# A change to a kernel

A Trainium2 kernel in raw Bass. Each change is traced through the code before it is run; then its result is given, and at the end why.

## The inputs

From the reference program:

~~~python
D_MODEL = 1024
BATCH = 1
SEQ = 512
DEPTH = 1
CHUNK = 64
EPS = 1e-6
NEG_INF = -1e30
SSD_EXPAND = 2
D_SSD = SSD_EXPAND * D_MODEL
SSD_HEAD_DIM = 64
SSD_HEADS = D_SSD // SSD_HEAD_DIM
SSD_GROUPS = 4
SSD_STATE = 128
CONV_K = 4
CONV_DIM = D_SSD + 2 * SSD_GROUPS * SSD_STATE
ATTN_HEAD_DIM = 64
ATTN_HEADS = D_MODEL // ATTN_HEAD_DIM
ATTN_KV_HEADS = 4
ROPE_DIM = ATTN_HEAD_DIM // 4
ROPE_THETA = 500000.0
IDX_HEADS = 8
IDX_DIM = 64
DSA_MAX_TOPK = 256
QBLOCK = 128
IN_SIZES = (D_SSD, CONV_DIM, SSD_HEADS,
            ATTN_HEADS * ATTN_HEAD_DIM, ATTN_KV_HEADS * ATTN_HEAD_DIM, ATTN_KV_HEADS * ATTN_HEAD_DIM,
            IDX_HEADS * IDX_DIM, IDX_DIM, IDX_HEADS,
            D_MODEL, D_MODEL)
IN_DIM = sum(IN_SIZES)
PEER_HEADS = 8
PEER_TOPK = 16
N_KEYS = 128
N_EXPERTS = N_KEYS * N_KEYS
PEER_DKEY = 128
PEER_BLOCK = 128
kernel_name = "hybrid_ssd_dsa_peer_adaln_block"
~~~

The reference program's inputs, by name, type and shape:

~~~text
x: float32 [1, 512, 1024]
c: float32 [1, 1024]
positions: int32 [1, 512]
w_ada: float32 [1, 1024, 6144]
b_ada: float32 [1, 6144]
g_norm1: float32 [1, 1024]
g_norm2: float32 [1, 1024]
w_in: float32 [1, 1024, 9320]
conv_w: float32 [1, 4, 3072]
conv_b: float32 [1, 3072]
dt_bias: float32 [1, 32]
a_log: float32 [1, 32]
d_skip: float32 [1, 32]
g_ssd: float32 [1, 2048]
q_norm_g: float32 [1, 64]
k_norm_g: float32 [1, 64]
w_ssd_br: float32 [1, 2048, 1024]
w_attn_br: float32 [1, 1024, 1024]
w_out: float32 [1, 1024, 1024]
w_peer_q: float32 [1, 1024, 1024]
peer_subkeys: float32 [1, 8, 2, 128, 64]
peer_u: float32 [1, 16384, 1024]
peer_v: float32 [1, 16384, 1024]
~~~

## The kernel

This version passes the check below. Parts that the changes do not touch are left out, as marked.

~~~python
from contextlib import ExitStack
import numpy as np
import concourse.bass as bass
from concourse import mybir
P = 128
T, D = 512, 1024
NT, NK = T // P, D // P
CHUNK = 64
EPS = 1e-6
NEG = -1e30
SSD_H, SSD_P, SSD_G, SSD_N = 32, 64, 4, 128
D_SSD = SSD_H * SSD_P
NY = D_SSD // P
NX = (D_SSD + 2 * SSD_G * SSD_N) // P
CONV_K = 4
AH, KVH, DH = 16, 4, 64
IH = 8
# ... lines 18 to 20 left out
PH, PK, NKEYS = 8, 16, 128
C_Z, C_XBC, C_DT = 0, 2048, 5120
C_Q, C_K, C_QI, C_KI, C_G = 5152, 6176, 6688, 7200, 7272
NSMALL = SSD_H + 64 + IH
CW = 512
GT = 8
# ... lines 27 to 29 left out
NUP = NKEYS
# ... lines 31 to 41 left out
class Steps:
    def __init__(self, eng, sem):
        self.eng, self.sem, self.n, self.off = eng, sem, 0, 0
# ... lines 45 to 48 left out
    def wait(self):
        self.eng.wait_ge(self.sem, self.n + self.off)
    def enter(self, i, per):
        self.start, self.per, self.off = self.n, per, i * per
    def leave(self, count):
        assert self.n - self.start == self.per, (self.n - self.start, self.per)
        self.n, self.off = self.start + self.per * count, 0
class Section:
    def __init__(self, before, blocks, units):
        self.blocks, self.units = blocks, units
        self.u0 = before.u1 if before else 0
        self.b0 = before.b1 if before else 0
        self.p0 = before.p1 if before else 0
# ... lines 62 to 85 stand in the diff
        return nc.alloc_sbuf_tensor_at(name, shape, dt, offset=BASE + int(kb * KB))
    xT = at("xT", [P, NK, T], F, 0)
    hTh = at("hTh", [P, NK, T], R, 16)
    hTl = at("hTl", [P, NK, T], R, 32)
    raw = at("raw", [P, 4, 1024], F, 48)
    whi = at("whi", [P, 2, 1024], R, 64)
    wlo = at("wlo", [P, 2, 1024], R, 72)
# ... lines 93 to 99 left out
    ident = const("ident", [P, P])
    ones = const("ones", [P, P])
    tri = const("tri", [P, P])
# ... lines 103 to 105 left out
    cT = const("cT", [P, NK])
# ... lines 107 to 111 left out
    convw = const("convw", [P, NX, CONV_K])
    convb = const("convb", [P, NX])
# ... lines 114 to 123 left out
    dt = const("dt", [P, NT, SSD_H])
    acs = const("acs", [P, NT, SSD_H])
    eacs = const("eacs", [P, NT, SSD_H])
# ... lines 127 to 156 stand in the diff
    zer = at("zer", [P, T], F, R0 + 68)
    eqm = at("eqm", [P, T], F, R0 + 70)
    cum = at("cum", [P, T], F, R0 + 72)
    selm = at("selm", [P, T], F, R0 + 74)
    asm = at("asm", [P, 3, AH], F, R0 + 89)
    tk8 = at("tk8", [P, 16], F, R0 + 90)
# ... lines 163 to 173 left out
    ysq = at("ysq", [P, T], F, R0 + 104)
    ssm = at("ssm", [P, 6, SSD_H], F, R0 + 106)
    acsT = at("acsT", [SSD_H, T], F, R0 + 108)
# ... lines 177 to 215 left out
    acs_d = nc.dram_tensor("acs_scratch", (SSD_H, T), F, kind="Internal").ap()
# ... lines 217 to 219 left out
    with ctx:
        bank = [ctx.enter_context(nc.psum_tensor(f"bank{i}", [P, 512], F)) for i in range(8)]
        def sem(name):
            return ctx.enter_context(nc.semaphore(name))
# ... lines 224 to 226 left out
        ada_in = [sem(f"ada_in{i}") for i in range(4)]
        hi_done, lo_done, unit_used = sem("hi_done"), sem("lo_done"), sem("unit_used")
# ... lines 229 to 235 stand in the diff
        craw_full, conv_done, silu_done = sem("craw_full"), sem("conv_done"), sem("silu_done")
        stg_full, stg_out = sem("stg_full"), [sem(f"stg_out{k}") for k in range(2)]
# ... lines 238 to 240 left out
        tp_free, ix_done, rl_full = sem("tp_free"), sem("ix_done"), sem("rl_full")
        rl_used, s_done, neg_max = sem("rl_used"), sem("s_done"), sem("neg_max")
        exp_done, pt_done, pt_evac = sem("exp_done"), sem("pt_done"), sem("pt_evac")
        pv_done, o_ready, ot_done = sem("pv_done"), sem("o_ready"), sem("ot_done")
        attn_ready, dt_in, sp_exp = sem("attn_ready"), sem("dt_in"), sem("sp_exp")
        sp_ln, sp_relu, ad_done = sem("sp_ln"), sem("sp_relu"), sem("ad_done")
        acs_done, acs_cp, acsT_tp = sem("acs_done"), sem("acs_cp"), sem("acsT_tp")
        acsT_ready, acsd_out, seg_in = sem("acsT_ready"), sem("acsd_out"), sem("seg_in")
# ... lines 249 to 260 left out
        selT_done, oh_made, w_done = sem("selT_done"), sem("oh_made"), sem("w_done")
# ... lines 262 to 268 stand in the diff
        w_out = [sem(f"w_out{k}") for k in range(2)]
        spilled = [sem(f"spilled{k}") for k in range(2)]
        block = ctx.enter_context(nc.Block())
        def last_unit_waits(eng, s, b, j):
            if j == 1:
                if not (isinstance(b, int) and s.b0 + b == 0):
                    eng.wait_ge(acc_done, 4 * s.b0 + b * 4)
# ... lines 276 to 281 left out
        def first_units(sp):
            sp.dma_start(raw[:, 0, 0:2 * NSMALL].rearrange("p (a c) -> p a c", a=2),
                         A["w_small"][0:256, :].rearrange("(a p) c -> p a c", a=2)).then_inc(raw_full[0], 16)
        def expert_free(eng, n, r=0):
            if isinstance(r, int) and n + r < 2:
                if n + r == 0:
                    eng.wait_ge(unit_used, PQ.p1)
                else:
                    eng.wait_ge(acc_done, 4 * PQ.b1)
            else:
                eng.wait_ge(up_done, r + (n - 1))
        def down_free(eng, n, r=0):
            if isinstance(r, int) and n + r < 2:
                eng.wait_ge(up_done, NUP - 1 + n + r)
            else:
                eng.wait_ge(down_done, r + (n - 1))
        def picks_evac(i):
# ... lines 299 to 305 stand in the diff
            for b in range(2):
                if i:
                    pe.wait_ge(attn_ready, 2 * i)
# ... lines 309 to 319 left out
        def _(sp):
            sp.dma_start(cT[:], A["cT"]).then_inc(consts_in, 16)
            for t, n in ((bada, "b_ada"), (g1, "g1"), (g2, "g2"), (convb, "conv_b"), (gssd, "g_ssd"), (posi, "pos")):
                sp.dma_start(t[:], A[n]).then_inc(consts_in, 16)
            sp.dma_start(convw[:], A["conv_w"].rearrange("p (m k) -> p m k", k=CONV_K)).then_inc(consts_in, 16)
            for t, n in ((dtb, "dt_bias"), (alog, "a_log"), (dskip, "d_skip"), (qg, "q_g"), (kg, "k_g")):
                sp.dma_start(t[:], A[n].partition_broadcast(P)).then_inc(consts_in, 16)
            wa = A["w_ada"].rearrange("(k p) n -> k p n", p=P)
            for k in range(NK):
                if k >= 2:
                    sp.wait_ge(ada_v_used, k - 1)
# ... lines 331 to 347 stand in the diff
                return w[256 * j:256 * j + 256, c0:c0 + n].rearrange("(a p) c -> p a c", a=2)
            w_in = A["w_in"]
            for j in range(1, 4):
                load(unit_src(A["w_small"], 0, NSMALL, j), SMALL, 0, j)
# ... lines 352 to 360 stand in the diff
                return
            for s, n in ((BR_S, "w_ssd_br"), (BR_A, "w_attn_br"), (OUT, "w_out"), (PQ, "w_peer_q")):
                cols = A[n].rearrange("(j a p) (b c) -> j p a b c", a=2, p=P, c=CW)
                with sp.Fori(0, s.blocks) as b:
                    for j in range(s.units):
# ... lines 366 to 372 stand in the diff
                    sp.dma_start(raw[:, j, :], four[j][0]).then_inc(raw_full[j], 16)
                with sp.Fori(1, NUP // 4) as c:
                    for j in range(4):
                        sp.wait_ge(split, c * 4 + (n0 + j - 3))
                        sp.dma_start(raw[:, j, :], four[j][bass.ds(c, 1)].rearrange("o p n -> p (o n)")
                                     ).then_inc(raw_full[j], 16)
            for m in range(NK):
                sp.wait_ge(out_made, m + 1)
# ... lines 381 to 383 left out
        def _(pool):
# ... lines 385 to 389 left out
            step.wait()
            step(pool.affine_select(out=ident[:], in_=ident[:], compare_op=ALU.not_equal, fill=1.0,
                                    base=0, pattern=[[-1, P]], channel_multiplier=1))
            step(pool.affine_select(out=tri[:], in_=tri[:], compare_op=ALU.is_ge, fill=0.0,
                                    base=0, pattern=[[1, P]], channel_multiplier=-1))
            step(pool.iota(iota[:], [[1, P]], base=0, channel_multiplier=0, allow_small_or_imprecise_dtypes=True))
# ... lines 396 to 434 stand in the diff
                pool.dma_start(seg[:], acs_d[:, i * P:(i + 1) * P].partition_broadcast(P)).then_inc(seg_in, 16)
# ... lines 436 to 481 left out
        def _(act):
            step = Steps(act, act_step)
            def hi(s, b, j):
                u = s.u0 + j + b * s.units
                act.wait_ge(raw_full[j % 4], 16 * (s.u0 // 4 + j // 4 + 1) + b * (4 * s.units))
                last_unit_waits(act, s, b, j)
                n = 2 * NSMALL if s is SMALL else 1024
                act.activation(whi[:, j % 2, 0:n], raw[:, j % 4, 0:n], ACT.Copy).then_inc(hi_done, 1)
            def hi_next(s, b, nxt, is_last):
                if is_last:
                    if nxt is not None:
                        hi(nxt, 0, 0)
                else:
                    hi(s, b + 1, 0)
# ... lines 496 to 505 left out
            for k in range(NK):
                act.wait_ge(h_made, k + 1)
                act.activation(hTh[:, k], hf[:, k], ACT.Copy).then_inc(h_hi, 1)
            def evac(s, b, t, dst, src, func=ACT.Copy, wait=True, free=True):
                if wait:
                    act.wait_ge(acc_done, 4 * s.b0 + t + 1 + b * 4)
                ins = act.activation(dst, src, func)
# ... lines 513 to 519 stand in the diff
            for t in range(NT):
                step(evac(SMALL, 0, t, dt[:, t], bank[t][:, 0:32], free=False))
                step(evac(SMALL, 0, t, qit[:, t, 512:576], bank[t][:, 32:96], wait=False, free=False))
                evac(SMALL, 0, t, wi[:, t], bank[t][:, 96:104], wait=False)
            for s, nxt in ((QI, KV), (KV, Q)):
# ... lines 525 to 527 left out
                for t in range(NT):
                    if s is QI:
                        evac(s, 0, t, qit[:, t, 0:512], bank[t][:])
                    else:
                        step(evac(s, 0, t, qk[:, t, 1024:1280], bank[t][:, 0:256], free=False))
                        evac(s, 0, t, vt[:, t], bank[t][:, 256:512], wait=False)
# ... lines 534 to 562 stand in the diff
                hi_next(s, b, nxt, is_last)
                if n >= 2:
                    act.wait_ge(stg_out[n % 2], 16 * (n // 2))
# ... lines 566 to 581 stand in the diff
            act.wait_ge(sp_ln, 1)
            act.activation(ysq[:, 256:384], ysq[:, 256:384], ACT.Ln).then_inc(sp_relu, 1)
            for n in range(17):
                dst = qT[:, n] if n < 8 else kT[:, n - 8] if n < 12 else qiT[:, n - 12] if n < 16 else kiT[:]
# ... lines 586 to 606 stand in the diff
                    act.activation(attnT[:, 4 * b:4 * b + 4, i * P:(i + 1) * P],
                                   bank[1 + b][:].rearrange("p (f t) -> p f t", f=4), ACT.Copy).then_inc(attn_ready, 1)
            for i in range(NT):
                nk = P * (i + 1)
                for h in range(AH):
# ... lines 612 to 617 left out
                    act.activation(pe_[:, n % 2, 0:nk], pm[:, n % 2, 0:nk], ACT.Exp, bias=asm[:, 0, h:h + 1],
                                   accum_out=asm[:, 1, h:h + 1]).then_inc(exp_done, 1)
# ... lines 620 to 625 stand in the diff
                act.wait_ge(b_done, i + 1)
                act.activation(btok[:].rearrange("p g n -> p (g n)"), bank[4][:], ACT.Copy).then_inc(b_copied, 1)
                act.wait_ge(alast_done, i + 1)
                step(act.activation(ssm[:, 1], ssm[:, 1], ACT.Exp))
                act.activation(ssm[:, 2], ssm[:, 0], ACT.Exp).then_inc(decay_done, 1)
                for g in range(SSD_G):
                    act.wait_ge(segmin_done, SSD_G * i + g + 1)
                    act.activation(seg[:, 8 * g:8 * g + 8], seg[:, 8 * g:8 * g + 8], ACT.Exp).then_inc(segexp_done, 1)
# ... lines 634 to 742 left out
            def gate_evac(c, n, first):
# ... lines 744 to 746 left out
                for q in range(2):
                    act.wait_ge(w_done, c * 16 + (2 * n + q + 1))
                    c0 = 8 * (n % 4) + 4 * q
# ... lines 750 to 786 left out
        def _(dve):
            step = Steps(dve, dve_step)
            def do(ins):
                step(ins)
                step.wait()
            def lo(s, b, j):
                dve.wait_ge(hi_done, s.u0 + j + 1 + b * s.units)
                n = 2 * NSMALL if s is SMALL else 1024
                dve.tensor_tensor(wlo[:, j % 2, 0:n], raw[:, j % 4, 0:n], whi[:, j % 2, 0:n].bitcast(F),
                                  ALU.subtract).then_inc(lo_done, 1)
            def lo_next(s, b, nxt, is_last):
                if is_last:
                    if nxt is not None:
                        lo(nxt, 0, 0)
                else:
                    lo(s, b + 1, 0)
# ... lines 803 to 837 left out
            for k in range(NK):
# ... lines 839 to 841 left out
                if k:
                    dve.wait_ge(h_hi, k)
                    dve.tensor_tensor(hTl[:, k - 1], hf[:, k - 1], hTh[:, k - 1].bitcast(F), ALU.subtract).then_inc(h_ready, 1)
# ... lines 845 to 901 stand in the diff
            do(dve.tensor_reduce(ssq, prep[:].rearrange("p t (h d) -> p t h d", d=DH), AX.X, ALU.add))
            dve.tensor_scalar(rms[:, 0, 0:80], rms[:, 0, 0:80], 1.0 / DH, EPS, ALU.mult, ALU.add).then_inc(qk_ms, 1)
            dtv = dt[:]
            u_, v_, w_, r_ = (ysq[:, 128 * n:128 * n + 128].rearrange("p (t h) -> p t h", h=SSD_H) for n in range(4))
# ... lines 906 to 918 left out
            for x4, nh in ((q4, 20), (qi4, 9)):
# ... lines 920 to 928 left out
                step.wait()
                for t in range(NT):
                    t1, t2 = x4[:, t, :, 0:ROT], x4[:, t, :, ROT:2 * ROT]
                    s4 = [pv[:, (4 * t + k) * 160:(4 * t + k) * 160 + nh * ROT].rearrange("p (h r) -> p h r", r=ROT) for k in range(4)]
# ... lines 933 to 939 stand in the diff
                step(dve.tensor_copy(kidup[:, :, e, :], qi4[:, :, IH]))
            step.wait()
            dve.sem_inc(prep_done, 1)
            do(dve.tensor_tensor(dtv, dtv, dtb[:].unsqueeze(1).to_broadcast([P, NT, SSD_H]), ALU.add))
# ... lines 944 to 956 left out
            dve.scalar_tensor_tensor(v_, dtv, -1.0, alog[:].unsqueeze(1).to_broadcast([P, NT, SSD_H]), ALU.mult,
                                     ALU.mult).then_inc(ad_done, 1)
            dve.wait_ge(tp_done, 17)
# ... lines 960 to 993 stand in the diff
                do(dve.tensor_tensor(selm[:, 0:nk], selm[:, 0:nk], cum[:, 0:nk], ALU.add))
                do(dve.tensor_scalar(m, selm[:, 0:nk], -1.0, -NEG, ALU.add, ALU.mult))
            def pt_copy(n):
                i = n // AH
                nk = P * (i + 1)
# ... lines 999 to 1002 left out
            for i in range(NT):
                nk = P * (i + 1)
# ... lines 1005 to 1023 left out
                for b in range(2):
                    dve.tensor_tensor(otok[:, 512 * b:512 * b + 512].rearrange("p (h d) -> p h d", d=DH),
                                      bank[7 if b == 0 else 3][:].rearrange("p (h d) -> p h d", d=DH),
# ... lines 1027 to 1035 stand in the diff
            for i in range(NT):
                dve.wait_ge(seg_in, 16 * (i + 1))
                do(dve.tensor_copy(ssm[:, 0], seg[:, :, P - 1]))
                dve.tensor_tensor(ssm[:, 1], ssm[:, 0], acs[:, i], ALU.subtract).then_inc(alast_done, 1)
# ... lines 1040 to 1278 left out
        def _(pe):
# ... lines 1280 to 1285 left out
            pe.wait_ge(ada_v_used, NK)
            for m in range(16):
                ins = pe.matmul(bank[4][:, m:m + 1], ada[:, m * P:(m + 1) * P], ones[:, 0:1], start=True, stop=True)
# ... lines 1289 to 1310 stand in the diff
                        if j == 0:
                            free_wait(s, b, t)
                        for a in range(2):
                            k = 2 * j + a
                            if rhs_wait and t == 0:
                                rhs_wait(k)
                            if token_major:
                                ht, lt = mh_[:, k, t * P:(t + 1) * P], ml_[:, k, t * P:(t + 1) * P]
                                three = ((ht, wh[:, a]), (ht, wl[:, a]), (lt, wh[:, a]))
                            else:
                                wht, wlt = wh[:, a, t * P:(t + 1) * P], wl[:, a, t * P:(t + 1) * P]
                                three = ((wht, mh_[:, k]), (wht, ml_[:, k]), (wlt, mh_[:, k]))
                            for q, (x, y) in enumerate(three):
                                ins = pe.matmul(bank[t][:, 0:ncols] if token_major else bank[t][:], x, y,
                                                start=(j == 0 and a == 0 and q == 0),
                                                stop=(j == s.units - 1 and a == 1 and q == 2))
                        if j == s.units - 1:
# ... lines 1328 to 1356 stand in the diff
                for t in range(NT):
                    src = qk[:, t, n * P:(n + 1) * P] if n < 8 else \
                        kdup[:, t, n - 8].rearrange("p e d -> p (e d)") if n < 12 else \
                        qit[:, t, (n - 12) * P:(n - 11) * P] if n < 16 else kidup[:, t].rearrange("p e d -> p (e d)")
# ... lines 1361 to 1381 stand in the diff
                if n >= 1:
# ... lines 1383 to 1386 left out
            def values(n):
# ... lines 1388 to 1393 left out
                for kt in range(i + 1):
# ... lines 1395 to 1401 stand in the diff
                    n = AH * i + h
# ... lines 1403 to 1405 left out
                    pe.matmul(bank[4 + n % 2][:, 0:nk], qT[o:o + 64, h // 2, i * P:(i + 1) * P],
                              kT[o:o + 64, h // (AH // KVH), 0:nk], start=True, stop=True).then_inc(s_done, 1)
# ... lines 1408 to 1415 left out
            weights_t(AH * NT - 1)
# ... lines 1417 to 1428 stand in the diff
                    for f in range(4):
                        ins = pe.transpose(bank[b][:, f * P:(f + 1) * P], xbc[:, 4 * b + f, cols], ident[:])
# ... lines 1431 to 1538 left out
            with pe.Fori(TAIL0, NUP, 4) as r:
                for n in range(4):
# ... lines 1541 to 1547 stand in the diff
                        pe.wait_ge(added, g * GT + (m - 1))
                    three_pass(bank[2 + m % 2], m % 2, lambda k: ach[:, par, k], lambda k: acl[:, par, k],
                               (lambda k: pe.wait_ge(act_ready, g * GT + (k + 1))) if m == 0 else None
# ... lines 1551 to 1558 left out
def lay_out(inp):
    a = {k: np.asarray(v) for k, v in inp.items()}
    col = lambda v: np.ascontiguousarray(v.reshape(-1, P).T)
    w_in = a["w_in"][0]
# ... lines 1563 to 1587 left out
~~~

## The check

Each version is built for the chip and then run in the instruction-level simulator with its race detector on. The run must end, and the outputs must be finite and agree with the reference within bounds. A version can fail by a data race, a semaphore race, a deadlock, NaN or inf, wrong values, a read of memory that it has not written, or a refusal by the build. The simulator fills memory that was never written with NaN and refuses most reads of bytes that still belong to an earlier tile.

## Change 1, to the kernel above

~~~diff
--- before.py
+++ after.py
@@ -62,24 +62,29 @@
         self.u1 = self.u0 + blocks * units
         self.b1 = self.b0 + blocks
         self.p1 = self.p0 + blocks * (units - 1)
+        self.l0 = self.u0
 def sections():
     small = Section(None, 1, 4)
     qi = Section(small, 1, 4)
     kv = Section(qi, 1, 4)
     q = Section(kv, 2, 4)
-    xbc = Section(q, 6, 4)
-    z = Section(xbc, 4, 4)
+    z = Section(q, 4, 4)
     gates = Section(z, 4, 4)
-    br_s = Section(gates, 2, 8)
+    xbc = Section(gates, 6, 4)
+    br_s = Section(xbc, 2, 8)
     br_a = Section(br_s, 2, 4)
     out = Section(br_a, 2, 4)
     pq = Section(out, 2, 4)
-    return small, qi, kv, q, xbc, z, gates, br_s, br_a, out, pq
+    for s in (xbc, br_s, br_a, out, pq):
+        s.l0 = s.u0 - (gates.u1 - z.u0)
+    return small, qi, kv, q, z, gates, xbc, br_s, br_a, out, pq
 def build(nc, A, stop=99):
     F, R, U32, I32 = mybir.dt.float32, mybir.dt.float32r, mybir.dt.uint32, mybir.dt.int32
     ALU, ACT, AX = mybir.AluOpType, mybir.ActivationFunctionType, mybir.AxisListType
-    SMALL, QI, KV, Q, XBC, Z, GATES, BR_S, BR_A, OUT, PQ = sections()
+    SMALL, QI, KV, Q, Z, GATES, XBC, BR_S, BR_A, OUT, PQ = sections()
     PU0 = PQ.u1
+    NMID = Z.blocks + GATES.blocks
+    PL0 = PU0 - 4 * NMID
     BASE = 16512
     KB = 1024
     def at(name, shape, dt, kb):
@@ -127,30 +132,31 @@
     wi = const("wi", [P, NT, IH])
     R0 = 88
     ada = at("ada", [P, 6 * D], F, R0)
-    adar = at("adar", [P, 4, 2048], F, R0 + 24)
+    adar = at("adar", [P, 2, 2048], F, R0 + 24)
+    adap = at("adap", [P, 2, 2048], F, R0 + 97)
     sq = at("sq", [P, NK, T], F, R0 + 56)
     hf = at("hf", [P, NK, T], F, R0 + 72)
     rms = at("rms", [P, 2, T], F, R0 + 88)
-    adat = at("adat", [P, 2048], F, R0 + 92)
+    adat = at("adat", [P, 2048], F, R0 + 40)
     xbc = at("xbc", [P, NX, T], F, R0)
     qk = at("qk", [P, NT, 1280], F, R0 + 48)
     qit = at("qit", [P, NT, 576], F, R0 + 68)
     vt = at("vt", [P, NT, 256], F, R0 + 77)
     craw = at("craw", [P, 4, T], F, R0 + 81)
     cacc = at("cacc", [P, 4, T], F, R0 + 89)
-    stg = at("stg", [P, 2, 4, CW], F, R0 + 97)
-    qT = at("qT", [P, 8, T], F, 16)
-    kT = at("kT", [P, 4, T], F, 32)
-    qiT = at("qiT", [P, 4, T], F, 40)
+    stg = at("stg", [P, 2, 4, CW], F, R0 + 32)
+    qT = at("qT", [P, 8, T], F, R0)
+    kT = at("kT", [P, 4, T], F, R0 + 16)
+    qiT = at("qiT", [P, 4, T], F, R0 + 24)
     kdup = at("kdup", [P, NT, KVH, 2, DH], F, R0 + 81)
     kidup = at("kidup", [P, NT, 2, DH], F, R0 + 89)
     kiT = at("kiT", [P, T], F, R0 + 91)
     prep = at("prep", [P, NT, 1280], F, R0 + 93)
-    score = at("score", [P, T], F, R0 + 93)
+    score = at("score", [P, NT - 1, T], F, R0 + 113)
     work = at("work", [P, T], F, R0 + 95)
     mb = at("mb", [P, 4, T], F, R0 + 97)
     rl = at("rl", [P, 4, T], F, R0 + 105)
-    pm = at("pm", [P, 2, T], F, R0 + 113)
+    pm = at("pm", [P, 2, T], F, R0 + 93)
     pe_ = at("pexp", [P, 2, T], F, R0 + 81)
     pts = at("pts", [P, 2, T], F, R0 + 85)
     otok = at("otok", [P, AH * DH], F, R0 + 64)
@@ -229,7 +235,7 @@
         acc_done, acc_free = sem("acc_done"), sem("acc_free")
         act_step, dve_step, pool_step, pe_step = sem("act_step"), sem("dve_step"), sem("pool_step"), sem("pe_step")
         consts_made = sem("consts_made")
-        cond_done, ada_v_used, ada_p_used = sem("cond_done"), sem("ada_v_used"), sem("ada_p_used")
+        cond_done, ada_v_used = sem("cond_done"), sem("ada_v_used")
         ada_ready, mod_done, mod_out = sem("ada_ready"), sem("mod_done"), sem("mod_out")
         sq_done, ssq_done, ms_done, rt_done = sem("sq_done"), sem("ssq_done"), sem("ms_done"), sem("rt_done")
         h_made, h_hi, h_ready = sem("h_made"), sem("h_hi"), sem("h_ready")
@@ -262,7 +268,7 @@
         w_evac, up_done, gelu_done = sem("w_evac"), sem("up_done"), sem("gelu_done")
         gated, act_hi, act_ready = sem("gated"), sem("act_hi"), sem("act_ready")
         down_done, added, gg_in = sem("down_done"), sem("added"), sem("gg_in")
-        up_split = sem("up_split")
+        up_split, mid_split = sem("up_split"), sem("mid_split")
         ain_in, ghl_hi = sem("ain_in"), sem("ghl_hi")
         out_made, out_done = sem("out_made"), sem("out_done")
         gate_in = [sem(f"gate_in{k}") for k in range(2)]
@@ -299,7 +305,7 @@
             nc.scalar.wait_ge(selT_tp, i + 1)
             nc.scalar.activation(selT[:, :, i * P:(i + 1) * P],
                                  bank[4][:, 0:3 * P].rearrange("p (a t) -> p a t", a=3), ACT.Copy).then_inc(selT_done, 1)
-        BR_S_free0 = BR_S.b0 - Z.blocks - GATES.blocks
+        BR_S_free0 = BR_S.b0 - NMID
         h_pair = (hTh, hTl)
         def out_t(pe, i):
             pe.wait_ge(o_ready, 2 * i + 2)
@@ -331,17 +337,17 @@
                 sp.dma_start(adar[:, k % 2], wa[k, :, 0:2048]).then_inc(ada_in[k % 2], 16)
                 if k == 1:
                     sp.dma_start(xT[:], A["xT"].rearrange("(k p) t -> p k t", p=P)).then_inc(x_in, 16)
-            for n in range(2 * NK):
-                k, c = n // 2, n % 2
-                if n >= 2:
-                    sp.wait_ge(ada_p_used, n - 1)
-                sp.dma_start(adar[:, 2 + c], wa[k, :, 2048 * (c + 1):2048 * (c + 2)]).then_inc(ada_in[2 + c], 16)
-                if n == 1:
-                    first_units(sp)
+            first_units(sp)
             def load(src, s, b, j):
-                u = s.u0 + j + b * s.units
-                if not (isinstance(u, int) and u < 4):
-                    sp.wait_ge(lo_done, u - 3)
+                if s is Z or s is GATES:
+                    if s is Z and isinstance(b, int):
+                        sp.wait_ge(lo_done, Z.l0 + j - 3)
+                    else:
+                        sp.wait_ge(mid_split, (0 if s is Z else 4 * Z.blocks) + j - 3 + b * 4)
+                elif s is XBC and isinstance(b, int):
+                    sp.wait_ge(mid_split, 4 * NMID + j - 3)
+                elif s is not SMALL:
+                    sp.wait_ge(lo_done, s.l0 + j - 3 + b * s.units)
                 sp.dma_start(raw[:, j % 4, 0:src_n(src)]
                              .rearrange("p (a c) -> p a c", a=2), src).then_inc(raw_full[j % 4], 16)
             def unit_src(w, c0, n, j):
@@ -352,9 +358,13 @@
             for s, c0 in ((QI, C_QI), (KV, C_K)):
                 for j in range(4):
                     load(unit_src(w_in, c0, CW, j), s, 0, j)
-            for s, c0 in ((Q, C_Q), (XBC, C_XBC), (Z, C_Z), (GATES, C_G)):
+            for s, c0 in ((Q, C_Q), (Z, C_Z), (GATES, C_G), (XBC, C_XBC)):
                 cols = w_in[:, c0:c0 + CW * s.blocks].rearrange("(j a p) (b c) -> j p a b c", a=2, p=P, c=CW)
-                with sp.Fori(0, s.blocks) as b:
+                peeled = s is Z or s is XBC
+                if peeled:
+                    for j in range(4):
+                        load(unit_src(w_in, c0, CW, j), s, 0, j)
+                with sp.Fori(1 if peeled else 0, s.blocks) as b:
                     for j in range(4):
                         load(cols[j][:, :, bass.ds(b, 1), :].rearrange("p a o c -> p a (o c)"), s, b, j)
             if stop <= 3:
@@ -366,7 +376,7 @@
                         load(cols[j][:, :, bass.ds(b, 1), :].rearrange("p a o c -> p a (o c)"), s, b, j)
             if stop <= 4:
                 return
-            for src, split, n0, last, n1 in ((A["U"], up_split, 0, lo_done, PU0), (A["V"], lo_done, PU0, up_split, NUP)):
+            for src, split, n0, last, n1 in ((A["U"], up_split, 0, lo_done, PL0), (A["V"], lo_done, PL0, up_split, NUP)):
                 four = src.rearrange("(c j) p n -> j c p n", j=4)
                 for j in range(4):
                     sp.wait_ge(last, n1 + j - 3)
@@ -396,39 +406,52 @@
             step(pool.iota(iota16[:], [[1, PK]], base=0, channel_multiplier=0, allow_small_or_imprecise_dtypes=True))
             step.wait()
             pool.sem_inc(consts_made, 1)
+            wa = A["w_ada"].rearrange("(k p) n -> k p n", p=P)
+            def load_ada(n):
+                k, c = n // 2, n % 2
+                pool.dma_start(adap[:, c], wa[k, :, 2048 * (c + 1):2048 * (c + 2)]).then_inc(ada_in[2 + c], 16)
+            load_ada(0)
+            load_ada(1)
             pool.wait_ge(cond_done, 1)
             for n in range(2 * NK):
                 k, c = n // 2, n % 2
                 dst = ada[:, 2048 * (c + 1):2048 * (c + 2)]
                 pool.wait_ge(ada_in[2 + c], 16 * (k + 1))
                 if k == 0:
-                    step(pool.tensor_scalar(dst, adar[:, 2 + c], cT[:, k:k + 1], 0.0, ALU.mult, ALU.add))
+                    step(pool.tensor_scalar(dst, adap[:, c], cT[:, k:k + 1], 0.0, ALU.mult, ALU.add))
                     step.wait()
-                    pool.sem_inc(ada_p_used, 1)
                 else:
                     if n > 2:
                         step.wait()
-                    step(pool.tensor_scalar(adat[:], adar[:, 2 + c], cT[:, k:k + 1], 0.0, ALU.mult, ALU.add))
+                    step(pool.tensor_scalar(adat[:], adap[:, c], cT[:, k:k + 1], 0.0, ALU.mult, ALU.add))
                     step.wait()
-                    pool.sem_inc(ada_p_used, 1)
                     step(pool.tensor_tensor(dst, dst, adat[:], ALU.add))
+                if n + 2 < 2 * NK:
+                    load_ada(n + 2)
             step.wait()
             pool.sem_inc(ada_ready, 1)
             zv = z_d.rearrange("t p (b c) -> p t b c", c=CW)
             gv = g_d.rearrange("(b m) p t -> b p m t", m=4)
-            for n in range(8):
+            def mid_lo(u):
+                if u < 4 * NMID:
+                    pool.wait_ge(hi_done, Z.u0 + u + 1)
+                    pool.tensor_tensor(wlo[:, u % 2], raw[:, u % 4], whi[:, u % 2].bitcast(F),
+                                       ALU.subtract).then_inc(mid_split, 1)
+            mid_lo(0)
+            for n in range(NMID):
+                for j in range(1, 5):
+                    mid_lo(4 * n + j)
                 pool.wait_ge(stg_full, 4 * n + 4)
                 pool.dma_start(zv[:, :, n, :] if n < 4 else gv[n - 4], stg[:, n % 2]).then_inc(stg_out[n % 2], 16)
+                if n == 1:
+                    pool.wait_ge(acsT_ready, 1)
+                    pool.dma_start(acs_d, acsT[:]).then_inc(acsd_out, 16)
             for k in range(2):
-                pool.wait_ge(stg_out[k], 16 * 4)
-            if stop <= 1:
-                return
-            pool.wait_ge(acsT_ready, 1)
-            pool.dma_start(acs_d, acsT[:]).then_inc(acsd_out, 16)
+                pool.wait_ge(stg_out[k], 16 * NMID // 2)
             pool.wait_ge(acsd_out, 16)
             if stop <= 2:
                 return
-            pool.wait_ge(attn_ready, 2 * NT)
+            pool.wait_ge(acc_done, 4 * XBC.b1)
             for i in range(NT):
                 if i:
                     pool.wait_ge(y_done, 8 * i)
@@ -513,7 +536,6 @@
                 if free:
                     ins.then_inc(acc_free, 1)
                 return ins
-            order = [SMALL, QI, KV, Q, XBC, Z, GATES]
             for j in range(1, 4):
                 hi(SMALL, 0, j)
             hi(QI, 0, 0)
@@ -534,29 +556,9 @@
             for b in range(2):
                 for j in range(1, 4):
                     hi(Q, b, j)
-                hi_next(Q, b, XBC, b == 1)
+                hi_next(Q, b, Z, b == 1)
                 for t in range(NT):
                     evac(Q, b, t, qk[:, t, 512 * b:512 * b + 512], bank[t][:])
-            def xbc_block(b, first, is_last):
-                for j in range(1, 4):
-                    hi(XBC, b, j)
-                hi_next(XBC, b, Z, is_last)
-                for t in range(4):
-                    act.wait_ge(acc_done, 4 * XBC.b0 + t + 1 + b * 4)
-                    if not first:
-                        act.wait_ge(conv_done, b * 4 + (t - 3))
-                    act.activation(craw[:, t], bank[t][:], ACT.Copy).then_inc(acc_free, 1)
-            def silus(b):
-                for t in range(4):
-                    act.wait_ge(conv_done, b * 4 + (t + 1))
-                    act.activation(xbc[:, bass.ds(b * 4 + t, 1), :], cacc[:, t:t + 1], ACT.Silu).then_inc(silu_done, 1)
-            xbc_block(0, True, False)
-            with act.Fori(1, XBC.blocks - 1) as b:
-                xbc_block(b, False, False)
-                silus(b - 1)
-            xbc_block(XBC.blocks - 1, False, True)
-            silus(XBC.blocks - 2)
-            silus(XBC.blocks - 1)
             def staged(s, b, func, n, is_last, nxt):
                 for j in range(1, 4):
                     hi(s, b, j)
@@ -566,16 +568,18 @@
                 for t in range(4):
                     act.wait_ge(acc_done, 4 * s.b0 + t + 1 + b * 4)
                     act.activation(stg[:, n % 2, t], bank[t][:], func).then_inc(stg_full, 1)
-            for s, func, n0, nxt in ((Z, ACT.Silu, 0, GATES), (GATES, ACT.Sigmoid, 4, BR_S)):
-                for b in range(4):
-                    staged(s, b, func, n0 + b, b == 3, nxt if not (stop <= 3 and s is GATES) else None)
-            if stop <= 1:
-                return
+            def mid_block(n):
+                if n < Z.blocks:
+                    staged(Z, n, ACT.Silu, n, n == Z.blocks - 1, GATES)
+                else:
+                    staged(GATES, n - Z.blocks, ACT.Sigmoid, n, n == NMID - 1, XBC)
             act.wait_ge(rope_arg, 2)
             act.activation(cosT[:], cosT[:], ACT.Sin).then_inc(rope_done, 1)
             act.activation(sinT[:], sinT[:], ACT.Sin).then_inc(rope_done, 1)
+            mid_block(0)
             act.wait_ge(qk_ms, 1)
             act.activation(rms[:, 1, 0:80], rms[:, 0, 0:80], ACT.Sqrt).then_inc(qk_rt, 1)
+            mid_block(1)
             act.wait_ge(dt_in, 1)
             step(act.activation(ysq[:, 0:128], ysq[:, 128:256], ACT.Exp, scale=-1.0))
             act.activation(alog[:], alog[:], ACT.Exp).then_inc(sp_exp, 1)
@@ -586,21 +590,22 @@
                 act.wait_ge(tp_done, n + 1)
                 act.activation(dst, bank[4 + n % 4][:], ACT.Copy).then_inc(tp_free, 1)
             act.wait_ge(acs_done, 1)
-            step(act.activation(acs[:].rearrange("p a b -> p (a b)"), bank[0][:, 0:128], ACT.Copy))
-            act.activation(eacs[:].rearrange("p a b -> p (a b)"), bank[0][:, 0:128], ACT.Exp).then_inc(acs_cp, 1)
+            step(act.activation(acs[:].rearrange("p a b -> p (a b)"), bank[4][:, 0:128], ACT.Copy))
+            act.activation(eacs[:].rearrange("p a b -> p (a b)"), bank[4][:, 0:128], ACT.Exp).then_inc(acs_cp, 1)
             act.wait_ge(acsT_tp, 1)
-            act.activation(acsT[:], bank[1][0:SSD_H, :], ACT.Copy).then_inc(acsT_ready, 1)
-            for i in range(NT):
+            act.activation(acsT[:], bank[5][0:SSD_H, :], ACT.Copy).then_inc(acsT_ready, 1)
+            act.wait_ge(acsd_out, 16)
+            for i in range(1, NT):
                 nk = P * (i + 1)
-                if i == 0:
-                    act.wait_ge(acsd_out, 16)
                 for h in range(IH):
-                    n = IH * i + h
+                    n = IH * (i - 1) + h
                     act.wait_ge(ix_done, n + 1)
                     if n >= 4:
                         act.wait_ge(rl_used, n - 3)
                     act.activation(rl[:, n % 4, 0:nk], bank[4 + n % 4][:, 0:nk], ACT.Relu,
                                    scale=DH ** -0.5).then_inc(rl_full, 1)
+            for n in range(2, NMID):
+                mid_block(n)
             def attn_out(i):
                 for b in range(2):
                     act.wait_ge(ot_done, 2 * i + b + 1)
@@ -620,6 +625,28 @@
                     if h == 1 and i:
                         attn_out(i - 1)
             attn_out(NT - 1)
+            def xbc_block(b, first, is_last):
+                for j in range(1, 4):
+                    hi(XBC, b, j)
+                hi_next(XBC, b, BR_S, is_last)
+                for t in range(4):
+                    act.wait_ge(acc_done, 4 * XBC.b0 + t + 1 + b * 4)
+                    if not first:
+                        act.wait_ge(conv_done, b * 4 + (t - 3))
+                    act.activation(craw[:, t], bank[t][:], ACT.Copy).then_inc(acc_free, 1)
+            def silus(b):
+                for t in range(4):
+                    act.wait_ge(conv_done, b * 4 + (t + 1))
+                    act.activation(xbc[:, bass.ds(b * 4 + t, 1), :], cacc[:, t:t + 1], ACT.Silu).then_inc(silu_done, 1)
+            for k in range(2):
+                act.wait_ge(stg_out[k], 16 * NMID // 2)
+            xbc_block(0, True, False)
+            with act.Fori(1, XBC.blocks - 1) as b:
+                xbc_block(b, False, False)
+                silus(b - 1)
+            xbc_block(XBC.blocks - 1, False, True)
+            silus(XBC.blocks - 2)
+            silus(XBC.blocks - 1)
             if stop <= 2:
                 return
             for i in range(NT):
@@ -845,57 +872,17 @@
             dve.wait_ge(h_hi, NK)
             dve.tensor_tensor(hTl[:, NK - 1], hf[:, NK - 1], hTh[:, NK - 1].bitcast(F), ALU.subtract).then_inc(h_ready, 1)
             lo(SMALL, 0, 0)
-            for s, nxt in ((SMALL, QI), (QI, KV), (KV, Q), (Q, XBC)):
+            for s, nxt in ((SMALL, QI), (QI, KV), (KV, Q), (Q, None)):
                 for b in range(s.blocks):
                     for j in range(1, 4):
                         lo(s, b, j)
                     lo_next(s, b, nxt, b == s.blocks - 1)
-                if s is SMALL:
+                if s is Q:
                     dve.wait_ge(mod_done, 2)
                     do(dve.tensor_tensor(mod[:, 16:48], bank[4][:, 16:48], bada[:, 16:48], ALU.add))
                     do(dve.scalar_tensor_tensor(a2[:], mod[:, 32:40], 1.0, g2[:], ALU.add, ALU.mult))
                     dve.sem_inc(mod_out, 1)
-            def conv(b, t, first):
-                m = b * 4 + t
-                cw = [convw[:].rearrange("p m k -> p (m k)")[:, bass.ds(m * CONV_K + k, 1)] for k in range(CONV_K)]
-                dve.wait_ge(acc_free, 4 * XBC.b0 + 1 + m)
-                if not first:
-                    dve.wait_ge(silu_done, m - 3)
-                do(dve.tensor_scalar(cacc[:, t], craw[:, t], cw[3], convb[:, bass.ds(m, 1)], ALU.mult, ALU.add))
-                for k in range(1, CONV_K):
-                    ins = dve.scalar_tensor_tensor(cacc[:, t, k:], craw[:, t, 0:T - k], cw[3 - k], cacc[:, t, k:],
-                                                   ALU.mult, ALU.add)
-                    if k < CONV_K - 1:
-                        do(ins)
-                    else:
-                        ins.then_inc(conv_done, 1)
-            for j in range(1, 4):
-                lo(XBC, 0, j)
-            lo(XBC, 1, 0)
-            def conv_block(b, is_last, first):
-                for j in range(1, 4):
-                    lo(XBC, b, j)
-                    conv(b - 1, j - 1, first)
-                lo_next(XBC, b, Z, is_last)
-                conv(b - 1, 3, first)
-            conv_block(1, False, True)
-            with dve.Fori(2, XBC.blocks - 1) as b:
-                step.enter(b - 2, 12)
-                conv_block(b, False, False)
-                step.leave(XBC.blocks - 3)
-            conv_block(XBC.blocks - 1, True, False)
-            for t in range(4):
-                conv(XBC.blocks - 1, t, False)
-            for s, nxt in ((Z, GATES), (GATES, BR_S)):
-                for b in range(4):
-                    for j in range(1, 4):
-                        lo(s, b, j)
-                    lo_next(s, b, nxt if not (stop <= 3 and s is GATES) else None, b == 3)
-            if stop <= 1:
-                return
-            dve.wait_ge(silu_done, NX)
-            for k in range(2):
-                dve.wait_ge(stg_out[k], 16 * 4)
+            dve.wait_ge(acc_free, 4 * Q.b1)
             q4 = qk[:].rearrange("p t (h d) -> p t h d", d=DH)
             do(dve.tensor_tensor(prep[:], qk[:], qk[:], ALU.mult))
             ssq = rms[:, 0, 0:80].rearrange("p (t h) -> p t h", h=20)
@@ -933,7 +920,6 @@
                     step(dve.tensor_tensor(t1, s4[0], s4[1], ALU.subtract))
                     step(dve.tensor_tensor(t2, s4[2], s4[3], ALU.add))
                 step.wait()
-            dve.wait_ge(silu_done, NX)
             for e in range(2):
                 for t in range(NT):
                     step(dve.tensor_copy(kdup[:, t, :, e, :], q4[:, t, AH:]))
@@ -960,34 +946,34 @@
             dve.wait_ge(acs_done, 1)
             do(dve.memset(zer[:], 0.0))
             do(dve.tensor_scalar(wi[:], wi[:], IH ** -0.5, None, ALU.mult))
-            for i in range(NT):
+            for i in range(1, NT):
                 nk = P * (i + 1)
+                sco = score[:, i - 1, 0:nk]
                 for h in range(IH):
-                    n = IH * i + h
+                    n = IH * (i - 1) + h
                     dve.wait_ge(rl_full, n + 1)
                     if h == 0:
-                        ins = dve.tensor_scalar(score[:, 0:nk], rl[:, n % 4, 0:nk], wi[:, i, h:h + 1], None, ALU.mult)
+                        ins = dve.tensor_scalar(sco, rl[:, n % 4, 0:nk], wi[:, i, h:h + 1], None, ALU.mult)
                     else:
                         dve.wait_ge(rl_used, n)
-                        ins = dve.scalar_tensor_tensor(score[:, 0:nk], rl[:, n % 4, 0:nk], wi[:, i, h:h + 1],
-                                                       score[:, 0:nk], ALU.mult, ALU.add)
+                        ins = dve.scalar_tensor_tensor(sco, rl[:, n % 4, 0:nk], wi[:, i, h:h + 1], sco, ALU.mult, ALU.add)
                     ins.then_inc(rl_used, 1)
-                dve.wait_ge(rl_used, IH * i + IH)
+            do(dve.memset(mb[:, 0, 0:P], 0.0))
+            do(dve.memset(mb[0:CHUNK, 0, CHUNK:P], NEG))
+            dve.wait_ge(rl_used, IH * (NT - 1))
+            for i in range(1, NT):
+                nk = P * (i + 1)
                 m = mb[:, i, 0:nk]
-                if i == 0:
-                    step(dve.memset(m, 0.0))
-                    step.wait()
-                    do(dve.memset(mb[0:CHUNK, 0, CHUNK:nk], NEG))
-                    continue
-                do(dve.memset(score[0:CHUNK, nk - CHUNK:nk], NEG))
+                sco = score[:, i - 1, 0:nk]
+                do(dve.memset(score[0:CHUNK, i - 1, nk - CHUNK:nk], NEG))
                 for r in range(TOPK // 8):
-                    src = score if r == 0 else work
-                    do(dve.max(tk8[:, 0:8], src[:, 0:nk]))
+                    src = sco if r == 0 else work[:, 0:nk]
+                    do(dve.max(tk8[:, 0:8], src))
                     if r < TOPK // 8 - 1:
-                        do(dve.match_replace(work[:, 0:nk], tk8[:, 0:8], src[:, 0:nk], -3e38))
-                do(dve.tensor_scalar(selm[:, 0:nk], score[:, 0:nk], tk8[:, 7:8], 0.0, ALU.is_gt, ALU.add,
+                        do(dve.match_replace(work[:, 0:nk], tk8[:, 0:8], src, -3e38))
+                do(dve.tensor_scalar(selm[:, 0:nk], sco, tk8[:, 7:8], 0.0, ALU.is_gt, ALU.add,
                                      accum_out=tk8[:, 8:9]))
-                do(dve.tensor_scalar(eqm[:, 0:nk], score[:, 0:nk], tk8[:, 7:8], None, ALU.is_equal))
+                do(dve.tensor_scalar(eqm[:, 0:nk], sco, tk8[:, 7:8], None, ALU.is_equal))
                 do(dve.tensor_tensor_scan(cum[:, 0:nk], eqm[:, 0:nk], zer[:, 0:nk], 0.0, ALU.add, ALU.add))
                 do(dve.tensor_scalar(tk8[:, 9:10], tk8[:, 8:9], -1.0, float(TOPK), ALU.mult, ALU.add))
                 do(dve.scalar_tensor_tensor(cum[:, 0:nk], cum[:, 0:nk], tk8[:, 9:10], eqm[:, 0:nk], ALU.is_le, ALU.mult))
@@ -1027,9 +1013,40 @@
                                       asm[:, 2, 8 * b:8 * b + 8].unsqueeze(2).to_broadcast([P, 8, DH]),
                                       ALU.mult).then_inc(o_ready, 1)
                 dve.wait_ge(o_ready, 2 * i + 2)
+            def conv(b, t, first):
+                m = b * 4 + t
+                cw = [convw[:].rearrange("p m k -> p (m k)")[:, bass.ds(m * CONV_K + k, 1)] for k in range(CONV_K)]
+                dve.wait_ge(acc_free, 4 * (XBC.b0 - NMID) + 1 + m)
+                if not first:
+                    dve.wait_ge(silu_done, m - 3)
+                do(dve.tensor_scalar(cacc[:, t], craw[:, t], cw[3], convb[:, bass.ds(m, 1)], ALU.mult, ALU.add))
+                for k in range(1, CONV_K):
+                    ins = dve.scalar_tensor_tensor(cacc[:, t, k:], craw[:, t, 0:T - k], cw[3 - k], cacc[:, t, k:],
+                                                   ALU.mult, ALU.add)
+                    if k < CONV_K - 1:
+                        do(ins)
+                    else:
+                        ins.then_inc(conv_done, 1)
+            for j in range(4):
+                lo(XBC, 0, j)
+            lo(XBC, 1, 0)
+            def conv_block(b, is_last, first):
+                for j in range(1, 4):
+                    lo(XBC, b, j)
+                    conv(b - 1, j - 1, first)
+                lo_next(XBC, b, BR_S, is_last)
+                conv(b - 1, 3, first)
+            conv_block(1, False, True)
+            with dve.Fori(2, XBC.blocks - 1) as b:
+                step.enter(b - 2, 12)
+                conv_block(b, False, False)
+                step.leave(XBC.blocks - 3)
+            conv_block(XBC.blocks - 1, True, False)
+            for t in range(4):
+                conv(XBC.blocks - 1, t, False)
             if stop <= 2:
                 return
-            dve.wait_ge(attn_ready, 2 * NT)
+            dve.wait_ge(silu_done, NX)
             do(dve.memset(st[:], 0.0))
             def bc(x, n=SSD_P):
                 return x.unsqueeze(2).to_broadcast([P, x.shape[1], n])
@@ -1289,22 +1306,24 @@
             ins.then_inc(mod_done, 1)
             def free_wait(s, b, t):
                 if s is Z or s is GATES:
-                    n = (0 if s is Z else 4)
-                    if s is Z and isinstance(b, int) and b == 0:
+                    if s is Z and b == 0:
                         pe.wait_ge(acc_free, 4 * (Z.b0 - 1) + t + 1)
                     else:
-                        pe.wait_ge(stg_full, 4 * (n - 1) + t + 1 + b * 4)
-                elif s is BR_S and b == 0:
-                    pe.wait_ge(stg_full, 28 + t + 1)
+                        pe.wait_ge(stg_full, 4 * (s.b0 - Z.b0 + b - 1) + t + 1)
+                elif s is XBC and isinstance(b, int):
+                    pe.wait_ge(attn_ready, 2 * NT)
                 else:
-                    base = s.b0 if s.b0 < Z.b0 else s.b0 - 8
+                    base = s.b0 if s.b0 < Z.b0 else s.b0 - NMID
                     n = 4 * (base - 1) + t + 1 + b * 4
                     if not (isinstance(n, int) and n <= 0):
                         pe.wait_ge(acc_free, n)
             def product(s, b, token_major, mov, ncols=CW, rhs_wait=None):
                 mh_, ml_ = mov
                 for j in range(s.units):
-                    pe.wait_ge(lo_done, s.u0 + j + 1 + b * s.units)
+                    if s is Z or s is GATES:
+                        pe.wait_ge(mid_split, 4 * (s.b0 - Z.b0 + b) + j + 1)
+                    else:
+                        pe.wait_ge(lo_done, s.l0 + j + 1 + b * s.units)
                     wh = whi[:, j % 2, 0:2 * ncols].rearrange("p (a c) -> p a c", a=2)
                     wl = wlo[:, j % 2, 0:2 * ncols].rearrange("p (a c) -> p a c", a=2)
                     for t in range(4):
@@ -1328,29 +1347,25 @@
                             ins.then_inc(acc_done, 1)
                     if j < s.units - 1:
                         ins.then_inc(unit_used, 1)
-            h = (hTh, hTl)
             pe.wait_ge(h_ready, NK)
-            product(SMALL, 0, True, h, NSMALL)
+            product(SMALL, 0, True, h_pair, NSMALL)
+            product(QI, 0, True, h_pair)
+            product(KV, 0, True, h_pair)
+            with pe.Fori(0, Q.blocks) as b:
+                product(Q, b, True, h_pair)
             pe.wait_ge(ada_ready, 1)
             for m in range(16, 48):
                 ins = pe.matmul(bank[4][:, m:m + 1], ada[:, m * P:(m + 1) * P], ones[:, 0:1], start=True, stop=True)
             ins.then_inc(mod_done, 1)
-            product(QI, 0, True, h)
-            product(KV, 0, True, h)
-            with pe.Fori(0, Q.blocks) as b:
-                product(Q, b, True, h)
-            with pe.Fori(0, XBC.blocks) as b:
-                product(XBC, b, False, h)
-            product(Z, 0, True, h)
-            with pe.Fori(1, Z.blocks) as b:
-                product(Z, b, True, h)
-            with pe.Fori(0, GATES.blocks) as b:
-                product(GATES, b, False, h)
-            if stop <= 1:
-                return
+            def mid_product(n):
+                if n < Z.blocks:
+                    product(Z, n, True, h_pair)
+                else:
+                    product(GATES, n - Z.blocks, False, h_pair)
+            mid_product(0)
+            mid_product(1)
             pe.wait_ge(prep_done, 1)
             pe.wait_ge(mod_out, 1)
-            pe.wait_ge(stg_full, 32)
             for n in range(17):
                 if n >= 4:
                     pe.wait_ge(tp_free, n - 3)
@@ -1361,21 +1376,24 @@
                     ins = pe.transpose(bank[4 + n % 4][:, t * P:(t + 1) * P], src, ident[:])
                 ins.then_inc(tp_done, 1)
             pe.wait_ge(ad_done, 1)
-            pe.matmul(bank[0][:, 0:P], tri[:], ysq[:, 128:256], start=True, stop=True).then_inc(acs_done, 1)
+            pe.wait_ge(tp_free, 17)
+            pe.matmul(bank[4][:, 0:P], tri[:], ysq[:, 128:256], start=True, stop=True).then_inc(acs_done, 1)
             pe.wait_ge(acs_cp, 1)
             for t in range(NT):
-                ins = pe.transpose(bank[1][0:SSD_H, t * P:(t + 1) * P], acs[:, t], ident[:])
+                ins = pe.transpose(bank[5][0:SSD_H, t * P:(t + 1) * P], acs[:, t], ident[:])
             ins.then_inc(acsT_tp, 1)
-            pe.wait_ge(tp_free, 17)
-            for i in range(NT):
+            pe.wait_ge(acsT_ready, 1)
+            for i in range(1, NT):
                 nk = P * (i + 1)
                 for h in range(IH):
-                    n = IH * i + h
+                    n = IH * (i - 1) + h
                     if n >= 4:
                         pe.wait_ge(rl_full, n - 3)
                     o = 64 * (h % 2)
                     pe.matmul(bank[4 + n % 4][:, 0:nk], qiT[o:o + 64, h // 2, i * P:(i + 1) * P], kiT[o:o + 64, 0:nk],
                               start=True, stop=True).then_inc(ix_done, 1)
+            for n in range(2, NMID):
+                mid_product(n)
             def weights_t(n):
                 i = n // AH
                 pe.wait_ge(exp_done, n + 1)
@@ -1395,7 +1413,8 @@
                     ins = pe.matmul(o, pts[:, n % 2, kt * P:(kt + 1) * P], vt[:, kt, g * DH:(g + 1) * DH],
                                     start=(kt == 0), stop=(kt == i))
                 ins.then_inc(pv_done, 1)
-            pe.wait_ge(rl_full, IH * NT)
+            pe.wait_ge(rl_full, IH * (NT - 1))
+            pe.wait_ge(stg_full, 4 * NMID)
             for i in range(NT):
                 nk = P * (i + 1)
                 for h in range(AH):
@@ -1417,12 +1436,15 @@
             values(AH * NT - 2)
             values(AH * NT - 1)
             out_t(pe, NT - 1)
+            product(XBC, 0, False, h_pair)
+            with pe.Fori(1, XBC.blocks) as b:
+                product(XBC, b, False, h_pair)
             if stop <= 2:
                 return
             for i in range(NT):
                 cols = slice(i * P, (i + 1) * P)
                 if i == 0:
-                    pe.wait_ge(attn_ready, 2 * NT)
+                    pe.wait_ge(silu_done, NX)
                 for b in range(4):
                     if i:
                         pe.wait_ge(y_done, 8 * i)
@@ -1541,7 +1563,7 @@
                     up_unit(n, r)
             def down_group(g, par, first):
                 for m in range(GT):
-                    pe.wait_ge(lo_done, g * GT + (PU0 + m + 1))
+                    pe.wait_ge(lo_done, g * GT + (PL0 + m + 1))
                     if first and m < 2:
                         pe.wait_ge(sc_full, 4 * NT)
                     else:
~~~

### Trace

**1. The diff in order.**
- `Section` and `sections()`: order becomes Q, Z, GATES, XBC, BR_S; new `l0` counts lo units without the Z and GATES units.
- Buffers: `adar` halves, `adap` is new; `adat`, `stg`, `qT`, `kT`, `qiT`, `pm` move; `score` becomes three rows.
- Semaphores: `ada_p_used` goes, `mid_split` comes.
- SP: `w_ada` columns above 2048 leave; `load` gets new waits; Z and XBC are peeled; U/V waits use `PL0`.
- Pool: loads `adap`, computes `wlo` for Z and GATES, sends `acs_d` in mid-loop, waits `acc_done` before `seg`.
- ACT: staged blocks interleave with the rope, dt and indexer work; XBC follows attention.
- DVE: the XBC and Z/GATES lo work leaves the front; scores of rows 1 to 3 come first, then selection; conv follows attention.
- PE: ada matmuls follow Q; mid products are split 2 + 6; acs uses banks 4 and 5; XBC follows attention; `down_group` uses `PL0`.

**2. Section numbers.** u0: SMALL 0, QI 4, KV 8, Q 12, Z 20, GATES 36, XBC 52, BR_S 76. b0: Z 5, GATES 9, XBC 13, BR_S 19. `l0`: XBC 20, BR_S 44. NMID = 8, and `PL0 = PU0 - 32`. Pool produces units 0 to 31: `mid_lo(0)`, then 4n+1 to 4n+4, with unit 32 refused by `if u < 4 * NMID`. DVE omits exactly 32 units, so 32 is the right subtraction.

**3. Can `load` overwrite a live `raw` slot?** Z, b=0, j=0 waits `lo_done` 17, so unit 16 is finished. Z, b=3, j=0 waits `mid_split` 9, so mid unit 8 is finished. GATES, b=0, j=0 waits 16-3 = 13, so unit 12 is finished. XBC peeled j=3 waits 32. XBC b=1, j=0 waits 20-3+4 = 21, the first XBC lo. BR_S j=0 waits 41, which is lo(XBC,5,0). Every wait names the occupant four units back. `hi` precedes each lo through `hi_done`, so both readers of the slot are covered.

**4. `wlo` now has two writers.** Pool waits `hi_done >= Z.u0 + u + 1`. ACT writes the matching `whi` slot only after its use waits (j=1 printed, other j left out), and the same products read `wlo`. PE waits `mid_split` 4*(block)+j+1 for mid blocks and `lo_done` for the others. For XBC j=0 it waits 21, the first DVE lo after the 20 early ones. `raw`, `whi` and `wlo` are all SBUF, so the Pool operand rule against PSUM is not touched.

**5. Modulation on Pool.** `adap` is R0+97..113, `adat` R0+40..48, `ada` R0..24. `load_ada(n + 2)` is issued after `step.wait()` following the only read of that half, so the overwrite is ordered. Each `ada_in[2+c]` has one DMA in flight and is awaited at 16*(k+1). These buffers now stay live during SMALL to Q; `qk` 48..68, `qit` 68..77 and `vt` 77..81 miss them. `stg` 32..48 covers `adat` and part of `adar`: its first write follows Z's `acc_done`, and PE passed `ada_ready` and `ada_v_used` earlier. `prep` 93..113 covers `adap`: DVE waits `mod_done` 2 first, which PE gives after `ada_ready`.

**6. Is `qT` at R0 written while `ada` is read?** ACT waits `tp_done`. The transposes sit behind `pe.wait_ge(mod_out, 1)`, which DVE gives after `mod_done` 2, the end of the ada matmuls. The same wait protects bank 4. `kT` 16..24 and `qiT` 24..32 are covered too.

**7. Does the DVE read evacuated data early?** `dve.wait_ge(acc_free, 4 * Q.b1)` is 20. SMALL, QI, KV and two Q blocks give exactly 4 each. For KV the `qk` copy carries only a step increment and the later `vt` copy carries `acc_free`. The Trainium skill's PSUM page states that the ScalarE queue is strict FIFO and that an engine-attached update fires on completion, so the earlier copy is behind the later one.

**8. Deadlock among the interleaved streams?** ACT stops at `rope_arg` before mid_block(0). DVE gives `qk_ms` with Q evacuated and `mod_done` 2, neither needing mid_block. The exact `rope_arg` lines are left out; in the old order ACT also met it before `qk_ms`. PE runs mid_product(0) and (1) before `prep_done`; ACT runs mid_block(0) before `qk_rt` and mid_block(1) before the dt exponent. Pool at n=1 does units 5 to 8, waits `stg_full` 8, sends, then waits `acsT_ready`. Unit 8's hi comes from mid_block(1)'s `hi_next`. Until `acsT_ready`, PE and ACT need no unit above 8. No cycle appears.

**9. Banks 0 to 3 in mid blocks.** Z b=0 waits `acc_free` 16+t+1; Z b=1 waits `stg_full` t+1; GATES b=0 waits 12+t+1. Attention starts after `stg_full` 32. acs goes to bank 4 after `tp_free` 17, acsT to bank 5, and the indexer begins after `acsT_ready`, which follows `acs_cp`. n=4 waits `rl_full` 1. Each reuse waits for its reader.

**10. Indexer and selection.** n runs 0 to 23 and PE waits `rl_full` 24. `rl` 105..113 covers `acsT` 108..110; ACT waits `acsd_out` 16 first. `score` is 113..119, one row per i, so row i=2 cannot overwrite row i=1 before selection. Its end is 16512 + 207*1024 = 228480 bytes, below 229376. `do(dve.memset(score[0:CHUNK, i - 1, ...` follows `rl_used` 24. Row 0 needs no score: its `mb` is the two memsets. `pm` 93..97 covers `work`, but both are DVE writes and each `work` operation ends in `do`. `mb[:, 3]` touches `ysq`, whose PE read is covered by `acs_done`.

**11. XBC after attention.** The h buffers stay intact because `qT`, `kT` and `qiT` left 16..48. `attnT` stands in left-out lines, so its place cannot be checked here. PE's b=0 waits `attn_ready` 8; b=1 waits `acc_free` 20+t+1. conv waits 21+m, matching XBC's evacuations. `xbc` R0..48 covers `stg` and `qT`: ACT waits both `stg_out` at 64, and XBC's `acc_done` is behind all attention matmuls. `craw` and `cacc` cover `pexp`, `pts`, `asm` and `pm`, whose last uses precede `attn_ready`.

**12. XBC pipeline.** lo(XBC,0,0..3) and lo(XBC,1,0) match ACT's first block. The Fori for b=2..4 takes 3 steps times 4, and `step.enter(b - 2, 12)` agrees. hi(BR_S,0,0) needs `lo_done` 41, given in conv_block(4), before ACT's last block needs it.

**13. SSD entry.** PE and DVE wait `silu_done` NX. Pool's `seg` waits `acc_done` 76 and `acsd_out`. The location of `seg` is left out. BR_S b=0 would wait 4*10+t+1 = 41+t, and `acc_free` reaches 44 after XBC.

**14. Weighing.** Counts, slots, banks and lifetimes close on the printed lines. The riskiest new access is ACT's `xbc` write over `stg`, closed by `act.wait_ge(stg_out[k], 16 * NMID // 2)`. What remains is the unseen placement of `attnT` and `seg`. The forecast is a pass.

Verdict before the run: it passes the check (chance of passing: 80 in 100).

### Result

The version passed the check.

## Why change 1 passed

A near version deadlocked:

~~~text
DeadlockException: Deadlock detected!
simulate(): machine quiescent with 53 timeline(s) still parked — deadlock:
  core 0 I-11109: parked on SemWait { wait: SyncWait { sync_type: semaphore, id: 111, ant_name: Some("lo_done"), wait_mode: sem_ge_reg, wait_value: None, wait_reg: Some("PE_tmp_11106") }, receive_overhead_ns: 29 }
  co
~~~

From that version to this one:

~~~diff
--- before.py
+++ after.py
@@ -1017,5 +1017,5 @@
                 m = b * 4 + t
                 cw = [convw[:].rearrange("p m k -> p (m k)")[:, bass.ds(m * CONV_K + k, 1)] for k in range(CONV_K)]
-                dve.wait_ge(acc_free, 4 * XBC.b0 + 1 + m)
+                dve.wait_ge(acc_free, 4 * (XBC.b0 - NMID) + 1 + m)
                 if not first:
                     dve.wait_ge(silu_done, m - 3)
~~~

The near version breaks the count in `conv`. `acc_free` is raised by SMALL, QI, KV and Q (4 + 4 + 4 + 8 = 20) and by XBC. Z and GATES raise `stg_full` instead. Moving XBC behind those eight blocks lifts `XBC.b0` from 5 to 13, so `dve.wait_ge(acc_free, 4 * (XBC.b0 - NMID) + 1 + m)` must remove them. It then waits 21 + m, the evacuation of XBC tile m.

The near version waits `4 * XBC.b0 + 1 + m`, which is 53 for the first conv. All XBC evacuations bring `acc_free` only to 44, so DVE stops there. It has then issued 20 early lo units, four of XBC block 0, `lo(XBC, 1, 0)` and `lo(XBC, 1, 1)`: 26. In `pe.Fori(1, XBC.blocks)`, PE at b=1, j=2 waits `lo_done` 20 + 2 + 1 + 4 = 27. This is likely the parked register wait on `lo_done` in the message, which prints no value.

The rule comes from the code: a wait must not exceed what the remaining increments can reach. In the earlier passing kernel XBC stood before Z, so `4 * XBC.b0` was 20 and right.

The trace in hindsight. Step 11 decided it: "conv waits 21+m, matching XBC's evacuations"; 4 × (13 − 8) + 1 + m confirms it. Step 14 ranked the `xbc` write over `stg` as the riskiest, a different place from the near version's fault.

Steps 4, 8, 11 and 13 rest partly on left-out lines: the other `hi` waits, `rope_arg`, `attnT` and `seg`. Step 10 also takes DVE as the writer of `pm`, which no printed line shows. The pass settles these doubts for the simulator and its race detector; nothing was run on a chip.

To carry over. When a section moves past blocks that signal another semaphore, recount each wait computed from its block index, on every engine, against the increments that semaphore really receives.
